# A change to a kernel

A Trainium2 kernel in Tile for eight cores. Each change is traced through the code before it is run; then its result is given, and at the end why.

## The inputs

From the reference program:

~~~python
D_MODEL = 2048
BATCH = 1
SEQ = 256
DEPTH = 1
CHUNK = 64
N_META = 16
EPS = 1e-6
D_SC = D_MODEL
SC_KERNEL = 3
MB_EXPAND = 2
D_INNER = MB_EXPAND * D_MODEL
MB_HEADDIM = 64
MB_HEADS = D_INNER // MB_HEADDIM
MB_GROUPS = 8
MB_STATE = 128
MB_CONV = 4
D_BC = MB_GROUPS * MB_STATE
D_XBC = D_INNER + 2 * D_BC
N_BRANCH = 2
D_FF = 5504
FFN_KERNEL = 3
IN_SIZES = (D_SC, D_SC, D_SC, D_INNER, D_XBC, MB_HEADS, N_BRANCH * D_MODEL)
D_IN_PROJ = 3 * D_SC + D_INNER + D_XBC + MB_HEADS + N_BRANCH * D_MODEL
kernel_name = "hybrid_shortconv_ssd_gated_block"
_drawn_inputs = setup_float32
def setup_float32(seed: int = 0) -> dict:
    key = jax.random.key(0)
    ks = jax.random.split(key, 24)
    f32 = jnp.float32
    nrm = lambda k, shape, s: jax.random.normal(k, shape, f32) * s
    x = nrm(ks[0], (BATCH, SEQ, D_MODEL), 1.0)
    meta_tokens = nrm(ks[1], (N_META, D_MODEL), 1.0)
    norm1_g = 1.0 + nrm(ks[2], (DEPTH, D_MODEL), 0.05)
    w_in = nrm(ks[3], (DEPTH, D_MODEL, D_IN_PROJ), D_MODEL ** -0.5)
    b_gate = nrm(ks[4], (DEPTH, N_BRANCH * D_MODEL), 0.1)
    sc_conv_w = nrm(ks[5], (DEPTH, SC_KERNEL, D_SC), SC_KERNEL ** -0.5)
    mb_conv_w = nrm(ks[6], (DEPTH, MB_CONV, D_XBC), MB_CONV ** -0.5)
    mb_conv_b = nrm(ks[7], (DEPTH, D_XBC), 0.01)
    dt0 = jnp.exp(jax.random.uniform(ks[8], (DEPTH, MB_HEADS), f32)
                  * (math.log(0.1) - math.log(0.001)) + math.log(0.001))
    dt_bias = dt0 + jnp.log(-jnp.expm1(-dt0))
    a_log = jnp.log(jax.random.uniform(ks[9], (DEPTH, MB_HEADS), f32, 1.0, 16.0))
    d_skip = 1.0 + nrm(ks[10], (DEPTH, MB_HEADS), 0.1)
    mb_norm_g = 1.0 + nrm(ks[11], (DEPTH, D_INNER), 0.05)
    w_a = nrm(ks[12], (DEPTH, D_SC, D_MODEL), D_SC ** -0.5)
    w_m = nrm(ks[13], (DEPTH, D_INNER, D_MODEL), D_INNER ** -0.5)
    w_o = nrm(ks[14], (DEPTH, D_MODEL, D_MODEL), D_MODEL ** -0.5)
    norm2_g = 1.0 + nrm(ks[15], (DEPTH, D_MODEL), 0.05)
    w_up = nrm(ks[16], (DEPTH, D_MODEL, 2 * D_FF), D_MODEL ** -0.5)
    ffn_conv_w = nrm(ks[17], (DEPTH, FFN_KERNEL, D_FF), FFN_KERNEL ** -0.5)
    ffn_conv_b = nrm(ks[18], (DEPTH, D_FF), 0.01)
    w_down = nrm(ks[19], (DEPTH, D_FF, D_MODEL), D_FF ** -0.5)
    normf_g = 1.0 + nrm(ks[20], (D_MODEL,), 0.05)
    return {"x": x, "meta_tokens": meta_tokens, "norm1_g": norm1_g, "w_in": w_in,
            "b_gate": b_gate, "sc_conv_w": sc_conv_w, "mb_conv_w": mb_conv_w,
            "mb_conv_b": mb_conv_b, "dt_bias": dt_bias, "a_log": a_log, "d_skip": d_skip,
            "mb_norm_g": mb_norm_g, "w_a": w_a, "w_m": w_m, "w_o": w_o, "norm2_g": norm2_g,
            "w_up": w_up, "ffn_conv_w": ffn_conv_w, "ffn_conv_b": ffn_conv_b,
            "w_down": w_down, "normf_g": normf_g}
def setup_float32(seed=0):
    import zlib
    import numpy as np
    out = dict(_drawn_inputs(seed))
    spreads = {}
    factors = {'mb_conv_b': 8.0, 'ffn_conv_b': 8.0}
    for name, (base, spread) in spreads.items():
        noise = np.random.default_rng([zlib.crc32(name.encode()), seed]).standard_normal(out[name].shape)
        drawn = base * np.exp(spread * noise) if base else spread * noise
        out[name] = __import__('jax').numpy.asarray(drawn.astype(out[name].dtype))
    for name, factor in factors.items():
        out[name] = (out[name] * factor).astype(out[name].dtype)
    return out
def setup_inputs():
    return {k: jnp.asarray(v).astype(jnp.bfloat16) for k, v in setup_float32(0).items()}
~~~

## The kernel

This version passes the check below.

~~~python
from contextlib import ExitStack
import concourse.bass as bass
from concourse import mybir
from concourse.masks import make_identity
C8 = ("core_a", "core_b", "hbm")
BF = mybir.dt.bfloat16
F32 = mybir.dt.float32
I32 = mybir.dt.int32
AL = mybir.AluOpType
AF = mybir.ActivationFunctionType
GROUPS = [list(range(8))]
EPS = 1e-6
D = 2048
KT = 16
def input_shard_spec():
    return {
        "w_a": (None, None, C8),
        "w_m": (None, None, C8),
        "w_o": (None, C8, None),
        "w_down": (None, C8, None),
        "sc_conv_w": (None, None, C8),
        "ffn_conv_w": (None, None, C8),
        "ffn_conv_b": (None, C8),
        "dt_bias": (None, C8),
        "a_log": (None, C8),
        "d_skip": (None, C8),
        "mb_norm_g": (None, C8),
    }
def kernel(tc, ins, outs):
    nc = tc.nc
    out = outs[0]
    V, S, P, T = nc.vector, nc.scalar, nc.gpsimd, nc.tensor
    es = ExitStack()
    with es:
        wp = es.enter_context(tc.sbuf_pool(name="wp", bufs=1))
        cp = es.enter_context(tc.sbuf_pool(name="cp", bufs=1))
        tp = es.enter_context(tc.sbuf_pool(name="tp", bufs=2))
        dp = es.enter_context(tc.tile_pool(name="dp", bufs=1, space=bass.MemoryType.DRAM))
        pp = es.enter_context(tc.psum_pool(name="pp", bufs=4))
        def acc():
            return pp.tile([128, 512], F32, name="acc", tag="acc", bufs=4)
        def tps(shape, dtype):
            return pp.tile(shape, dtype, name="tps", tag="tps", bufs=2)
        def tf(shape=(128, 288)):
            return tp.tile(list(shape), F32, name="tf", tag="tf", bufs=4)
        def tb(shape=(128, 288)):
            return tp.tile(list(shape), BF, name="tb", tag="tb", bufs=6)
        def yacc():
            return pp.tile([128, 512], F32, name="yps", tag="yps", bufs=2)
        def rsqrt(dst, x, t):
            V.tensor_scalar(dst.bitcast(I32), x.bitcast(I32), -0.5, 1597463007.0, AL.mult, AL.add)
            for _ in range(2):
                V.tensor_tensor(t, dst, dst, AL.mult)
                V.scalar_tensor_tensor(t, x, -0.5, t, AL.mult, AL.mult)
                V.scalar_tensor_tensor(dst, t, 1.5, dst, AL.add, AL.mult)
        def xchg(dst, src, stream, **kw):
            with tc.collective(replica_groups=GROUPS, shared_outs=[dst], sems=1, stream=stream) as cc:
                (recv,) = cc.sems
                inc = cc.remote_dma_broadcast_einops(dst, src, remote_sem=recv, **kw)
                cc.wait_inc(recv, inc, acquire=[dst])
        def bcast(dst, src, pat, stream):
            xchg(dst, src, stream, repeat=pat)
        def a2a(dst, src, pat, stream):
            xchg(dst, src, stream, rearrange=pat)
        def rsc(dst, src, stream, pat, **kw):
            with tc.collective(replica_groups=GROUPS, shared_outs=[dst], shared_ins=[src], sems=1, stream=stream) as cc:
                (recv,) = cc.sems
                inc = cc.remote_dma_broadcast_einops(dst, src, remote_sem=recv, reduce=pat, op=AL.add, **kw)
                cc.wait_inc(recv, inc, acquire=[dst], acquire_for_writing=[src])
        def kload(t, src, k0, k1, step):
            for q in range(k0, k1, step):
                nc.sync.dma_start(out=t[:, q:q + step, :], in_=src[:, q:q + step, :])
        def wtile(shape, name, off):
            return wp.tile(shape, BF, name=name, offset=off)
        EO = 93184
        xt = wtile([128, 2, D], "xt", EO)
        mt = wtile([16, D], "mt", EO + 8192)
        mq = wtile([16, D], "mq", 84992)
        sqa = wtile([128, D], "sqa", EO + 12288)
        nc.sync.dma_start(out=mt[:], in_=ins["meta_tokens"][:, :])
        def xload(b):
            for h in range(2):
                nc.sync.dma_start(out=xt[:, b, h * 1024:(h + 1) * 1024],
                                  in_=ins["x"][0, b * 128:(b + 1) * 128, h * 1024:(h + 1) * 1024])
        xload(0)
        r1 = cp.tile([128, 128], BF, name="r1")
        r2 = cp.tile([128, 128], BF, name="r2")
        V.memset(r1[:], 0.0)
        g1r = cp.tile([16, 128], BF, name="g1r")
        S.dma_start(out=g1r[:], in_=ins["norm1_g"][0].rearrange("(k p) -> k p", p=128))
        ident = cp.tile([128, 128], BF, name="ident")
        make_identity(nc, ident[:])
        epst = cp.tile([128, 1], F32, name="epst")
        V.memset(epst[:], EPS)
        dum = cp.tile([128, 1], F32, name="dum")
        S.activation(dum[:], epst[:], AF.Sqrt)
        ones = cp.tile([128, 128], BF, name="ones")
        V.memset(ones[:], 1.0)
        wdum = acc()
        for i in range(20):
            T.matmul(wdum[:, 0:128], ones[:], ones[:], start=True, stop=True)
        pid_s = nc.sync.partition_id()
        pid_g = nc.gpsimd.partition_id()
        mw, mb = ins["mb_conv_w"], ins["mb_conv_b"]
        P.dma_start(out=r1[24:28, :], in_=mb[0, bass.ds(pid_g * 512, 512)].rearrange("(j p) -> j p", p=128))
        for i in range(2):
            P.dma_start(out=r1[16 + 4 * i:20 + 4 * i, :], in_=mw[0, :, bass.ds(pid_g * 128 + 4096 + 1024 * i, 128)])
            P.dma_start(out=r1[28 + i:29 + i, :], in_=mb[0:1, bass.ds(pid_g * 128 + 4096 + 1024 * i, 128)])
        P.dma_start(out=r1[32:38, :], in_=ins["sc_conv_w"][0].rearrange("k (j p) -> (k j) p", p=128))
        P.dma_start(out=r1[38:42, :], in_=ins["mb_norm_g"][0].rearrange("(j p) -> j p", p=128))
        d8 = cp.tile([8, 3], BF, name="d8")
        for i, n in enumerate(("dt_bias", "a_log", "d_skip")):
            P.dma_start(out=d8[:, i:i + 1], in_=ins[n][0].rearrange("(h o) -> h o", o=1))
        wv = ins["w_in"][0].rearrange("(k p) c -> p k c", p=128)
        wxs = wtile([128, 16, 512], "wxs", 0)
        kload(wxs, wv[:, :, bass.ds(pid_s * 512 + 10240, 512)], 0, 8, 2)
        xload(1)
        kload(wxs, wv[:, :, bass.ds(pid_s * 512 + 10240, 512)], 8, 16, 2)
        def wload(name, off, n, col):
            t = wtile([128, 16, n], name, off)
            kload(t, wv[:, :, bass.ds(pid_s * n + col, n)], 0, 16, 4 if n == 256 else 8)
            return t
        for k in range(4):
            nc.sync.dma_start(out=r1[4 * k:4 * k + 4, :], in_=mw[0, k, bass.ds(pid_s * 512, 512)].rearrange("(j p) -> j p", p=128))
        wdt = wload("wdt", 40960, 8, 16384)
        wB = wload("wB", 44032, 128, 14336)
        wz = [wtile([128, 16, 256], "wz%d" % i, 52224 + 8192 * i) for i in range(2)]
        wvz = wv[:, :, bass.ds(pid_s * 512 + 6144, 512)]
        kload(wz[0], wvz[:, :, 0:256], 0, 16, 4)
        wC = wload("wC", 48128, 128, 15360)
        kload(wz[1], wvz[:, :, 256:512], 0, 16, 4)
        wc = wload("wc", 16384, 256, 2048)
        wh = wload("wh", 24576, 256, 4096)
        wb = wload("wb", 32768, 256, 0)
        wga = wload("wga", 68608, 256, 16448)
        wgm = wload("wgm", 76800, 256, 18496)
        ss = cp.tile([128, 24], F32, name="ss")
        rs = cp.tile([128, 4], F32, name="rs")
        xnT = wtile([128, 16, 272], "xnT", 136512)
        p1 = cp.tile([128, 58], F32, name="p1")
        V.memset(ss[:], 1.0)
        def sq_a(src, n, c, lo, hi):
            S.activation(sqa[0:n, lo:hi], src[:, lo:hi], AF.Square, accum_out=ss[0:n, c:c + 1])
        def sq_v(src, n, c, lo, hi):
            V.scalar_tensor_tensor(sqa[0:n, lo:hi], src[:, lo:hi], 1.0, src[:, lo:hi], AL.mult, AL.mult,
                                   accum_out=ss[0:n, c:c + 1])
        dgx = cp.tile([128, 2, 128], BF, name="dgx")
        def xtrans(b):
            for i, (k0, k1) in enumerate(((0, 4), (4, 7), (7, 11), (11, 14), (14, 16))):
                n = k1 - k0
                px = tps([128, 512], F32) if i in (2, 3) else yacc()
                px = px[:, 0:128 * n].rearrange("p (k t) -> p k t", t=128)
                for k in range(k0, k1):
                    T.matmul(px[:, k - k0, :], xt[:, b, k * 128:(k + 1) * 128], dgx[:, b, :], start=True, stop=True)
                dst = xnT[:, :, 16 + 128 * b:144 + 128 * b]
                if i % 2 == 1:
                    for k in range(k0, k1):
                        S.activation(dst[:, k], px[:, k - k0, :], AF.Copy, scale=p1[:, k:k + 1])
                else:
                    V.tensor_tensor(dst[:, k0:k1], px, p1[:, k0:k1].unsqueeze(2).to_broadcast([128, n, 128]), AL.mult)
        x0, x1 = xt[:, 0, :], xt[:, 1, :]
        ET = mybir.EngineType
        d8f = cp.tile([8, 4], F32, name="d8f")
        def root_s(i, c):
            S.activation(rs[:, i:i + 1], ss[:, c + 4:c + 5], AF.Sqrt, bias=epst[:], scale=1.0 / D)
        def root_v(i):
            V.reciprocal(rs[:, i:i + 1], rs[:, i:i + 1])
        def xdiag(b):
            V.tensor_scalar(dgx[:, b, :], ident[:], rs[:, 2 * b:2 * b + 1], None, AL.mult)
        def dummies(n):
            for i in range(n):
                T.matmul(wdum[:, 0:128], ones[:], ones[:], start=True, stop=True)
        with tc.manual_schedule(engines={ET.PE, ET.Activation, ET.DVE}):
            sq_a(mt[:], 16, 8, 0, 1024)
            V.scalar_tensor_tensor(mq[:, 0:1024], mt[:, 1024:2048], 1.0, mt[:, 1024:2048], AL.mult, AL.mult,
                                   accum_out=ss[0:16, 9:10])
            pg1 = tps([128, 16], BF)
            T.transpose(pg1[:], g1r[:], ident[0:16, 0:16])
            V.tensor_copy(p1[:, 0:16], pg1[:])
            V.tensor_reduce(ss[:, 12:13], ss[:, 8:10], mybir.AxisListType.X, AL.add)
            sq_a(x0, 128, 0, 0, 576)
            sq_v(x0, 128, 1, 576, 1024)
            root_s(1, 8)
            sq_a(x0, 128, 2, 1600, 2048)
            sq_v(x0, 128, 3, 1024, 1600)
            root_v(1)
            dg = cp.tile([16, 16], BF, name="dg")
            V.tensor_scalar(dg[:], ident[0:16, 0:16], rs[0:16, 1:2], None, AL.mult)
            V.tensor_reduce(ss[:, 4:5], ss[:, 0:4], mybir.AxisListType.X, AL.add)
            dummies(22)
            pm = tps([128, 16, 16], F32)
            for k in range(16):
                T.matmul(pm[:, k, :], mt[:, k * 128:(k + 1) * 128], dg[:], start=True, stop=True)
            root_s(0, 0)
            root_v(0)
            dummies(4)
            xdiag(0)
            V.tensor_tensor(xnT[:, :, 0:16], pm[:], p1[:, 0:16].unsqueeze(2).to_broadcast([128, 16, 16]), AL.mult)
            xtrans(0)
            sq_a(x1, 128, 16, 0, 512)
            sq_v(x1, 128, 17, 512, 1024)
            sq_a(x1, 128, 18, 1024, 1536)
            sq_v(x1, 128, 19, 1536, 2048)
            V.tensor_reduce(ss[:, 20:21], ss[:, 16:20], mybir.AxisListType.X, AL.add)
            root_s(2, 16)
            root_v(2)
            xdiag(1)
            pxs = [acc() for _ in range(4)]
            def xs_part(lo, hi, k0, k1):
                for k in range(k0, k1):
                    for j in range(4):
                        T.matmul(pxs[j][:, lo:hi], wxs[:, k, j * 128:(j + 1) * 128], xnT[:, k, lo:hi],
                                 start=k == 0, stop=k == 15)
            xs_part(0, 144, 0, 11)
            xtrans(1)
            xs_part(0, 144, 11, 16)
            pdt = tps([128, 512], F32)
            for k in range(16):
                g = 32 * (k % 4)
                T.matmul(pdt[g:g + 8, 0:272], wdt[:, k, :], xnT[:, k, :], start=k < 4, stop=k >= 12,
                         tile_position=(0, g))
            pt = tps([128, 128], BF)
            T.transpose(pt[:], r1[:], ident[:])
            V.tensor_copy(p1[:, 16:46], pt[:, 0:30])
            V.tensor_copy(p1[:, 48:58], pt[:, 32:42])
            xs_part(144, 272, 0, 4)
            for j in range(4):
                for k in range(4, 16):
                    T.matmul(pxs[j][:, 144:272], wxs[:, k, j * 128:(j + 1) * 128], xnT[:, k, 144:272],
                             start=False, stop=k == 15)
            V.memset(d8f[:], 0.0)
            identf = cp.tile([8, 8], F32, name="identf")
            V.tensor_copy(identf[:], ident[0:8, 0:8])
            blk = cp.tile([128, 8, 16], F32, name="blk")
            sel8 = cp.tile([128, 8], BF, name="sel8")
            V.tensor_tensor(sel8[:], ident[:, 0:8], ident[:, 32:40], AL.add)
            V.tensor_tensor(sel8[:], sel8[:], ident[:, 64:72], AL.add)
            t16 = cp.tile([128, 16], F32, name="t16")
            V.tensor_reduce(t16[:], ident[:].rearrange("p (c i) -> p i c", i=16), mybir.AxisListType.X, AL.add)
            selc = cp.tile([128, 8, 128], BF, name="selc")
            P.memset(selc[:], 0.0)
            sd = selc[:, 0, 0:16]
            sd = bass.AP(sd.tensor, sd.offset, [sd.ap[0], (144, 8), (1, 16)])
            V.tensor_copy(sd, t16[:].unsqueeze(1).to_broadcast([128, 8, 16]))
            V.tensor_copy(blk[:], t16[:].unsqueeze(1).to_broadcast([128, 8, 16]))
        spl = cp.tile([128, 272], BF, name="spl")
        P.memset(spl[:], 0.0)
        cmask = cp.tile([128, 272], BF, name="cmask")
        P.memset(cmask[:], 1.0)
        for o2, n in ((0, 128), (128, 128), (256, 16)):
            P.affine_select(out=cmask[:, o2:o2 + n], in_=cmask[:, o2:o2 + n], pattern=[[1, n]], compare_op=AL.is_ge, fill=0.0,
                            base=0, channel_multiplier=-1)
        sel = cp.tile([128, 8, 128], BF, name="sel")
        P.tensor_copy(sel[:], sel8[:].unsqueeze(2).to_broadcast([128, 8, 128]))
        xsT = cp.tile([128, 4, 272], BF, name="xsT")
        bct = cp.tile([128, 2, 272], BF, name="bct")
        def conv_silu(ps, dst, wi, wstep, bi):
            a = tf()
            S.activation(a[:, 0:272], ps, AF.Copy, scale=p1[:, wi + 3 * wstep:wi + 3 * wstep + 1])
            for k in (2, 1, 0):
                d = 3 - k
                V.scalar_tensor_tensor(a[:, d:272], ps[:, 0:272 - d], p1[:, wi + k * wstep:wi + k * wstep + 1], a[:, d:272],
                                       AL.mult, AL.add)
            S.activation(dst, a[:, 0:272], AF.Silu, bias=cbias[:, bi - 40:bi - 39])
        V.tensor_copy(d8f[:, 0:3], d8[:])
        S.activation(d8f[:, 3:4], d8f[:, 1:2], AF.Exp)
        dv = cp.tile([8, 272], F32, name="dv")
        du = cp.tile([8, 272], F32, name="du")
        dtT = cp.tile([8, 272], F32, name="dtT")
        acT = cp.tile([8, 272], F32, name="acT")
        one8 = cp.tile([8, 272], F32, name="one8")
        V.memset(one8[:], 1.0)
        V.tensor_scalar(dv[:], pdt[0:8, 0:272], d8f[:, 0:1], None, AL.add)
        for g in (32, 64, 96):
            V.tensor_tensor(dv[:], pdt[g:g + 8, 0:272], dv[:], AL.add)
        V.scalar_tensor_tensor(du[:], dv[:], -1.0, dv[:], AL.mult, AL.min)
        S.activation(du[:], du[:], AF.Exp)
        S.activation(du[:], du[:], AF.Ln, bias=1.0)
        cbias = cp.tile([128, 6], F32, name="cbias")
        S.activation(cbias[0:8, 0:6], du[:, 0:6], AF.Copy)
        S.activation(cbias[:], p1[:, 40:46], AF.Copy)
        V.scalar_tensor_tensor(dtT[:], dv[:], 0.0, du[:], AL.max, AL.add)
        V.tensor_scalar(dv[:], dtT[:], d8f[:, 3:4], -1.0, AL.mult, AL.mult)
        V.tensor_tensor_scan(acT[:], one8[:], dv[:], 0.0, AL.mult, AL.add)
        P.tensor_copy(spl[0:8, :], acT[:])
        P.tensor_tensor(du[:], acT[:], spl[0:8, :], AL.subtract)
        P.tensor_copy(spl[32:40, :], du[:])
        spm = cp.tile([8, 272], BF, name="spm")
        P.tensor_copy(spm[:], du[:])
        P.tensor_tensor(du[:], du[:], spm[:], AL.subtract)
        P.tensor_copy(spl[64:72, :], du[:])
        P.tensor_copy(r2[0:1, 0:1], spl[64:65, 0:1])
        P.memset(r2[:], 0.0)
        P.dma_start(out=r2[0:16, :], in_=ins["norm2_g"][0].rearrange("(k p) -> k p", p=128))
        for i in range(2):
            P.dma_start(out=r2[16 + 2 * i:18 + 2 * i, :],
                        in_=ins["b_gate"][0, bass.ds(pid_g * 256 + 2048 * i, 256)].rearrange("(j p) -> j p", p=128))
        fw, fb = ins["ffn_conv_w"], ins["ffn_conv_b"]
        for k in range(3):
            P.dma_start(out=r2[24 + 6 * k:29 + 6 * k, :], in_=fw[0, k, 0:640].rearrange("(j p) -> j p", p=128))
            P.dma_start(out=r2[29 + 6 * k:30 + 6 * k, 0:48], in_=fw[0, k:k + 1, 640:688])
        P.dma_start(out=r2[42:47, :], in_=fb[0, 0:640].rearrange("(j p) -> j p", p=128))
        P.dma_start(out=r2[47:48, 0:48], in_=fb[0:1, 640:688])
        halo = dp.tile([8, 2, D], BF, name="halo")
        P.dma_start(out=halo[0], in_=ins["meta_tokens"][14:16, :])
        P.dma_start(out=halo[1:8], in_=ins["x"][0, 0:112, :].rearrange("(s i) d -> s i d", i=16)[:, 14:16, :])
        gfr = cp.tile([8, 256], BF, name="gfr")
        P.dma_start(out=gfr[:], in_=ins["normf_g"].rearrange("(c f) -> c f", c=8))
        gsel = cp.tile([8, 8, 16], BF, name="gsel")
        P.tensor_copy(gsel[:], ident[0:8, 0:8].unsqueeze(2).to_broadcast([8, 8, 16]))
        xrT = cp.tile([128, 2, 16, 18], BF, name="xrT")
        xrs = []
        for b in range(2):
            xr = wp.tile([18, D], BF, name="xr%d" % b, offset=119040 + 4608 * b)
            P.tensor_copy(xr[0:1, 0:1], spl[64:65, 0:1])
            if b == 0:
                P.dma_start(out=xr[0:2, :], in_=halo[bass.ds(pid_g, 1)].rearrange("o i d -> (o i) d"))
                P.dma_start(out=xr[2:18, :], in_=ins["x"][0, bass.ds(pid_g * 16, 16), :])
            else:
                P.dma_start(out=xr[:], in_=ins["x"][0, bass.ds(pid_g * 16 + 126, 18), :])
            xrs.append(xr)
        for j in range(4):
            conv_silu(pxs[j][:, 0:272], xsT[:, j, :], 16 + j, 4, 40 + j)
        def proj(w, c0, lo, hi=272, ps=None):
            ps = ps or acc()
            for k in range(16):
                T.matmul(ps[:, 0:hi - lo], w[:, k, c0:c0 + 128], xnT[:, k, lo:hi], start=k == 0, stop=k == 15)
            return ps
        def xdt_prep():
            xdt = cp.tile([128, 3, 512], BF, name="xdt")
            pn01, pn2 = tps([128, 2, 512], BF), tps([128, 512], BF)
            for c in range(3):
                n = 128 if c < 2 else 16
                pn = pn01[:, c, :] if c < 2 else pn2[0:16]
                for j in range(4):
                    T.transpose(pn[:, j * 128:(j + 1) * 128], xsT[:, j, c * 128:c * 128 + n], ident[:])
                V.tensor_tensor(xdt[0:n, c, :].rearrange("p (h q) -> p h q", q=64), pn.rearrange("p (h q) -> p h q", q=64),
                                dts[c][0:n].unsqueeze(2).to_broadcast([n, 8, 64]), AL.mult)
            return xdt
        def prep():
            r8 = cp.tile([8, 64], F32, name="r8")
            V.memset(r8[:], 1.0)
            V.tensor_scalar(r8[:], r8[:], d8f[:, 2:3], None, AL.mult)
            pst = tps([128, 64], F32)
            pd8 = pst[0:64, 48:56]
            T.transpose(pd8, r8[:], identf[:])
            dsk = cp.tile([128, 4], F32, name="dsk")
            for i in range(2):
                V.tensor_copy(dsk[64 * i:64 * i + 64, :], pd8.rearrange("p (j t) -> p t j", t=2)[:, i, :])
            sc = cp.tile([128, 6, 8], F32, name="sc")
            V.memset(sc[:], 0.0)
            for i, src in enumerate((dtT, acT)):
                for c in range(2):
                    T.transpose(pst[:, 8 * (2 * i + c):8 * (2 * i + c) + 8], src[:, c * 128:(c + 1) * 128], identf[:])
                T.transpose(pst[0:16, 32 + 8 * i:40 + 8 * i], src[:, 256:272], identf[:])
            V.tensor_copy(sc[:, 0:4, :], pst[:, 0:32].rearrange("p (c h) -> p c h", h=8))
            V.tensor_copy(sc[0:16, 4:6, :], pst[0:16, 32:48].rearrange("p (c h) -> p c h", h=8))
            dts = [sc[:, 0, :], sc[:, 1, :], sc[:, 4, :]]
            nac = cp.tile([128, 6, 8], F32, name="nac")
            V.tensor_scalar(nac[:], sc[:], -1.0, None, AL.mult)
            nacs = [nac[:, 2, :], nac[:, 3, :], nac[:, 5, :]]
            return dts, nacs, dsk
        zz = cp.tile([128, 4, 258], BF, name="zz")
        with tc.manual_schedule(engines={ET.PE}):
            for i, w in enumerate((wB, wC)):
                ps = proj(w, 0, 0, ps=yacc())
                conv_silu(ps[:, 0:272], bct[:, i, :], 32 + 4 * i, 1, 44 + i)
                for j in range(2):
                    pz = proj(wz[i], j * 128, 14)
                    S.activation(zz[:, 2 * i + j, :], pz[:, 0:258], AF.Silu)
                    if (i, j) == (1, 0):
                        xdt = xdt_prep()
                if i == 0:
                    dts, nacs, dsk = prep()
        ya = cp.tile([128, 2, 258], BF, name="ya")
        def projg(w, c0, lo):
            ps = acc()
            for k in range(16):
                T.matmul(ps[:, 0:272 - lo], w[:, k, c0:c0 + 128], xnT[:, k, lo:272], start=k == 0, stop=k == 15)
                yield
            return ps
        def sconv():
            for j in range(2):
                pc = yield from projg(wc, j * 128, 12)
                csb = tb()
                S.activation(csb[:, 0:260], pc[:, 0:260], AF.Copy)
                ph = yield from projg(wh, j * 128, 12)
                u = tb()
                V.tensor_tensor(u[:, 0:260], ph[:, 0:260], csb[:, 0:260], AL.mult)
                cv = tf()
                S.activation(cv[:, 0:258], u[:, 2:260], AF.Copy, scale=p1[:, 52 + j:53 + j])
                V.scalar_tensor_tensor(cv[:, 0:258], u[:, 1:259], p1[:, 50 + j:51 + j], cv[:, 0:258], AL.mult, AL.add)
                V.scalar_tensor_tensor(cv[:, 0:258], u[:, 0:258], p1[:, 48 + j:49 + j], cv[:, 0:258], AL.mult, AL.add)
                pb = yield from projg(wb, j * 128, 14)
                V.tensor_tensor(ya[:, j, :], pb[:, 0:258], cv[:, 0:258], AL.mult)
        scg = sconv()
        def fill(n):
            for _ in range(n):
                next(scg, None)
        cbm = cp.tile([128, 432], BF, name="cbm")
        V.memset(cbm[:, 256:272], 0.0)
        y2 = cp.tile([128, 4, 258], BF, name="y2")
        mms = {}
        CH = ((0, 0, 128), (128, 128, 128), (256, 256, 16))
        YM = ((0, 0, 0, 128), (0, 272, 128, 144), (1, 128, 128, 128), (1, 416, 256, 16), (2, 256, 256, 16))
        def head(h):
            pa = tps([128, 512], F32)
            ee = tp.tile([128, 432], BF, name="ee", bufs=3)
            sg = tp.tile([128, 272], F32, name="sg", bufs=3)
            T.matmul(pa[:, 0:272], sel[0:96, h, :], spl[0:96, :], start=True, stop=True)
            for c, (o2, t0, n) in enumerate(CH):
                V.tensor_scalar(sg[:, o2:o2 + n], pa[:, t0:t0 + n], nacs[c][:, h:h + 1], 0.0, AL.add, AL.min)
            S.activation(ee[:, 272:416], pa[:, 128:272], AF.Exp, bias=nacs[0][:, h:h + 1])
            S.activation(ee[:, 416:432], pa[:, 256:272], AF.Exp, bias=nacs[1][:, h:h + 1])
            S.activation(ee[:, 0:272], sg[:], AF.Exp)
            mm = tp.tile([128, 432], BF, name="mm", bufs=4)
            V.tensor_tensor(mm[:], ee[:], cbm[:], AL.mult)
            mms[h] = mm
        sqs = {}
        def pair(j):
            yp = yacc()
            for i, (c, o2, t0, n) in enumerate(YM):
                ns = 128 if c < 2 else 16
                for g in (2 * j, 2 * j + 1):
                    q = 64 * (g % 2)
                    T.matmul(yp[q:q + 64, t0:t0 + n], xdt[0:ns, c, 64 * g:64 * g + 64], mms[g][0:ns, o2:o2 + n],
                             start=i < 2, stop=i in (0, 4))
            V.scalar_tensor_tensor(y2[:, j, :], xsT[:, j, 14:272], dsk[:, j:j + 1], yp[:, 14:272], AL.mult, AL.add)
            V.tensor_tensor(y2[:, j, :], y2[:, j, :], zz[:, j, :], AL.mult)
            sqs[j] = tb()
            S.activation(sqs[j][:, 0:258], y2[:, j, :], AF.Square)
        HV = ((0, 130), (130, 128))
        ym = [cp.tile([128, 4, HV[b][1]], BF, name="ym%d" % b) for b in range(2)]
        ymR = [wtile([128, 8, 4, HV[b][1]], "ymR%d" % b, EO + 8320 * b) for b in range(2)]
        def gnorm():
            pss = yacc()
            for j in range(4):
                T.matmul(pss[:, 0:258], ones[:], sqs[j][:, 0:258], start=j == 0, stop=j == 3)
            ry = tf()
            S.activation(ry[:, 0:258], pss[:, 0:258], AF.Sqrt, bias=epst[:], scale=1.0 / 512.0)
            V.reciprocal(ry[:, 0:258], ry[:, 0:258])
            for b, (lo, n) in enumerate(HV):
                s = slice(lo, lo + n)
                for j in range(4):
                    V.scalar_tensor_tensor(ym[b][:, j, :], y2[:, j, s], p1[:, 54 + j:55 + j], ry[:, s], AL.mult, AL.mult)
                bcast(ymR[b][:], ym[b][:], "R p a f -> S p R a f", "m%d" % b)
        with tc.manual_schedule(engines={ET.PE}):
            fill(8)
            pcb = tps([128, 512], F32)
            BT, CT = bct[:, 0, :], bct[:, 1, :]
            for c, (o2, n) in enumerate(((0, 128), (128, 128), (256, 16))):
                T.matmul(pcb[0:n, o2:o2 + n], BT[:, o2:o2 + n], CT[:, o2:o2 + n], start=True, stop=True)
            T.matmul(pcb[:, 272:416], BT[:, 0:128], CT[:, 128:272], start=True, stop=True)
            T.matmul(pcb[:, 416:432], BT[:, 128:256], CT[:, 256:272], start=True, stop=True)
            V.tensor_tensor(cbm[:, 0:256], pcb[:, 0:256], cmask[:, 0:256], AL.mult)
            V.tensor_tensor(cbm[0:16, 256:272], pcb[0:16, 256:272], cmask[0:16, 256:272], AL.mult)
            V.tensor_copy(cbm[:, 272:432], pcb[:, 272:432])
            head(0)
            fill(4)
            head(1)
            for h in range(2, 8):
                fill(9)
                head(h)
                if h % 2 == 1:
                    pair(h // 2 - 1)
            fill(18)
            pair(3)
            fill(10)
            gnorm()
            fill(100)
        yaA = wtile([128, 8, 2, 258], "yaA", 128256)
        bcast(yaA[:], ya[:], "R p a f -> S p R a f", "a")
        wa = wtile([128, 16, 256], "wa", 44032)
        kload(wa, ins["w_a"][0].rearrange("(k p) c -> p k c", p=128), 0, 16, 4)
        wm = wtile([128, 32, 256], "wm", 52224)
        kload(wm, ins["w_m"][0].rearrange("(k p) c -> p k c", p=128), 0, 32, 4)
        wo = wtile([128, 2, D], "wo", 84992)
        for h in range(2):
            kload(wo[:, :, h * 1024:(h + 1) * 1024], ins["w_o"][0].rearrange("(k p) c -> p k c", p=128)[:, :, h * 1024:(h + 1) * 1024], 0, 2, 1)
        p2 = cp.tile([128, 48], F32, name="p2")
        pt2 = tps([128, 128], BF)
        T.transpose(pt2[:], r2[:], ident[:])
        V.tensor_copy(p2[:, 0:16], pt2[:, 0:16])
        V.tensor_copy(p2[:, 20:48], pt2[:, 20:48])
        V.tensor_scalar(p2[:, 16:20], pt2[:, 16:20], 0.5, None, AL.mult)
        wup = []
        wuv = ins["w_up"][0].rearrange("(k p) c -> p k c", p=128)
        def wup_load(q, dep):
            t = wtile([128, 4, 1376], "wup%d" % q, 11008 * q)
            for h in range(2):
                for i in range(2):
                    if dep is not None and (q > 0 or h == 1):
                        V.tensor_copy(t[0:1, 2 * h, 688 * i:688 * i + 1], dep)
                    nc.sync.dma_start(out=t[:, 2 * h:2 * h + 2, 688 * i:688 * i + 688],
                                      in_=wuv[:, 4 * q + 2 * h:4 * q + 2 * h + 2, bass.ds(pid_s * 688 + 5504 * i, 688)])
            wup.append(t)
        wup_load(0, ym[1][0:1, 0, 0:1])
        wup_load(1, ym[1][0:1, 0, 0:1])
        for b in range(2):
            pr = tps([128, 16, 18], BF)
            for k in range(16):
                T.transpose(pr[:, k, :], xrs[b][:, k * 128:(k + 1) * 128], ident[0:18, 0:18])
            S.activation(xrT[:, b], pr[:], AF.Copy)
        tg = cp.tile([128, 4, 258], BF, name="tg")
        t1 = cp.tile([128, 2, 258], F32, name="t1")
        mix = cp.tile([128, 2, 258], BF, name="mix")
        recv1 = [wtile([128, 8, 288] if b == 0 else [128, 288], "recv1%d" % b, 109824 + 4608 * b) for b in range(2)]
        part = [wtile([128, 8, 16, 18], "part%d" % b, 119040 + 4608 * b) for b in range(2)]
        every = [wtile([128, 8, 16, 18], "every%d" % b, (136512, 128256)[b]) for b in range(2)]
        wd = wtile([128, 6, D], "wd", 44032)
        def wd_load(b, dep):
            for m in range(3 * b, 3 * b + 3):
                n = 128 if m < 5 else 48
                V.tensor_copy(wd[0:1, m, 0:1], dep)
                if m < 5:
                    nc.sync.dma_start(out=wd[:, m, :], in_=ins["w_down"][0, 128 * m:128 * m + n, :])
                else:
                    V.tensor_copy(wd[64:65, m, 0:1], dep)
                    for i in range(2):
                        nc.sync.dma_start(
                            out=wd[64 * i:64 * i + n, m, :].rearrange("p (c t f) -> p c t f", t=2, f=512)[:, :, i, :],
                            in_=ins["w_down"][0, 640:688, :].rearrange("p (c t f) -> p c t f", t=2, f=512)[:, :, i, :])
        hres = cp.tile([128, 2, 256], BF, name="hres")
        gf = cp.tile([128, 256], BF, name="gf")
        pgf = tps([128, 256], F32)
        T.matmul(pgf[:], gsel[:].rearrange("p c i -> p (c i)"), gfr[:], start=True, stop=True)
        S.activation(gf[:], pgf[:], AF.Copy)
        def norm2(b):
            hft = tf()
            hf = hft[:].rearrange("p (d t) -> p d t", t=18)
            if b == 0:
                pr = yacc()
                for r in range(8):
                    T.matmul(pr[:, 0:288], ident[:], recv1[b][:, r, :], start=r == 0, stop=r == 7)
                pr = pr[:, 0:288]
            else:
                pr = recv1[b][:]
            V.tensor_tensor(hf, pr.rearrange("p (d t) -> p d t", t=18), xrT[:, b], AL.add)
            sq = tb()
            S.activation(sq[:], hft[:], AF.Square)
            hb = tb()
            V.tensor_copy(hb[:, 0:256].rearrange("p (j c i) -> p c j i", j=2, c=8),
                          hf.rearrange("p (c j) t -> p c j t", j=2)[:, :, :, 2:18])
            yield
            p18 = tps([128, 18], F32)
            for k in range(16):
                T.matmul(p18[:], ones[:], sq[:, 18 * k:18 * k + 18], start=k == 0, stop=k == 15)
            hgt = tf()
            hg = hgt[:].rearrange("p (d t) -> p d t", t=18)
            V.tensor_tensor(hg, hf, p2[:, 0:16].unsqueeze(2).to_broadcast([128, 16, 18]), AL.mult)
            n18 = tp.tile([128, 3, 18], F32, name="n18")
            V.tensor_scalar(n18[:, 0, :], p18[:], 1.0 / D, EPS, AL.mult, AL.add)
            if b == 0:
                S.activation(n18[:, 1, :], n18[:, 0, :], AF.Sqrt)
                V.reciprocal(n18[:, 1, :], n18[:, 1, :])
            else:
                rsqrt(n18[:, 1, :], n18[:, 0, :], n18[:, 2, :])
            xn2 = tb()
            x3 = xn2[:].rearrange("p (d t) -> p d t", t=18)
            V.tensor_tensor(x3, hg, n18[:, 1, :].unsqueeze(1).to_broadcast([128, 16, 18]), AL.mult)
            bcast(every[b][:], x3, "R p d t -> S p R d t", "e%d" % b)
            if b == 0:
                wup_load(3, x3[0:1, 0, 0:1])
            yield
            pz = tps([128, 256], BF)
            for j in range(2):
                T.transpose(pz[:, j * 128:(j + 1) * 128], hb[:, j * 128:(j + 1) * 128], ident[:])
            S.activation(hres[:, b, :], pz[:], AF.Copy)
            yield
        def gate(b, q):
            lo, n = HV[b]
            pg = proj((wga, wgm)[q // 2], (q % 2) * 128, 14 + lo, 14 + lo + n, yacc() if (b, q) == (1, 0) else None)
            S.activation(tg[:, q, lo:lo + n], pg[:, 0:n], AF.Tanh, bias=p2[:, 16 + q:17 + q], scale=0.5)
        n2 = [norm2(0), norm2(1)]
        with tc.manual_schedule(engines={ET.PE}):
            for q in range(4):
                gate(0, q)
            for b, (lo, n) in enumerate(HV):
                s = slice(lo, lo + n)
                if b == 1:
                    for q in range(1, 4):
                        gate(1, q)
                    S.activation(dum[:], tg[:, 3, 257:258], AF.Sqrt, bias=epst[:], scale=0.0)
                    next(n2[0])
                for j in range(2):
                    pa = acc()
                    for k in range(16):
                        T.matmul(pa[:, 0:n], wa[:, k, j * 128:(j + 1) * 128], yaA[:, k // 2, k % 2, s], start=k == 0, stop=k == 15)
                    V.scalar_tensor_tensor(t1[:, j, s], tg[:, j, s], 1.0, pa[:, 0:n], AL.add, AL.mult)
                if b == 1:
                    next(n2[0])
                for j in range(2):
                    pm_ = acc()
                    for k in range(32):
                        T.matmul(pm_[:, 0:n], wm[:, k, j * 128:(j + 1) * 128], ymR[b][:, k // 4, k % 4, :], start=k == 0, stop=k == 31)
                    tm = tf()
                    V.scalar_tensor_tensor(tm[:, 0:n], tg[:, 2 + j, s], 1.0, pm_[:, 0:n], AL.add, AL.mult)
                    V.tensor_tensor(mix[:, j, s], tm[:, 0:n], t1[:, j, s], AL.add)
                if b == 0:
                    gate(1, 0)
                else:
                    next(n2[0])
                GR = [(d0, min(3, 16 - d0)) for d0 in range(0, 16, 3)]
                phs = [acc() if gi < 4 else yacc() for gi in range(6)]
                def wom(gi, d, j):
                    o = 130 * (d - GR[gi][0])
                    T.matmul(phs[gi][:, o:o + 130], wo[:, j, d * 128:(d + 1) * 128], mix[:, j, 128 * b:128 * b + 130],
                             start=j == 0, stop=j == 1)
                for gi, (d0, nd) in enumerate(GR):
                    wom(gi, d0, 0)
                for gi, (d0, nd) in enumerate(GR):
                    wom(gi, d0, 1)
                    for d in range(d0 + 1, d0 + nd):
                        wom(gi, d, 0)
                        wom(gi, d, 1)
                for gi, (d0, nd) in enumerate(GR):
                    ph_ = phs[gi]
                    a0 = ph_[:, 0:130]
                    src = bass.AP(a0.tensor, a0.offset, [a0.ap[0], (16, 8), (130, nd), (1, 18)])
                    if gi % 2 == 0:
                        V.tensor_scalar(part[b][:, :, d0:d0 + nd, :], src, 0.5, None, AL.mult)
                    else:
                        S.activation(part[b][:, :, d0:d0 + nd, :], src, AF.Copy, scale=0.5)
                if b == 0:
                    wup_load(2, part[0][0:1, 0, 15, 0:1])
                if b == 0:
                    a2a(recv1[b][:], part[b][:].rearrange("p s d t -> p s (d t)"), "R p S f -> S p R f", "r%d" % b)
                else:
                    rsc(recv1[b][:], part[b][:].rearrange("p s d t -> p s (d t)"), "r%d" % b, "R p S f -> S p f")
        fin = [wtile([128, D], "fin%d" % b, EO + 4096 * b) for b in range(2)]
        recvF = [wtile([128, 8, 256] if b else [128, 256], "recvF%d" % b, EO + 8192 + 4096 * b) for b in range(2)]
        gath = [wtile([128, D], "gath%d" % b, 119040 + 4096 * b) for b in range(2)]
        act = [tp.tile([128, 6, 128], BF, name="act") for b in range(2)]
        cyc = [0]
        def facc():
            cyc[0] += 1
            return yacc() if cyc[0] % 3 == 0 else acc()
        def up(b, ms):
            for m in ms:
                n = 128 if m < 5 else 48
                o = 0 if m < 5 else 64
                pu = facc()
                puv = pu[0:n, 0:144].rearrange("p (r t) -> p r t", t=18)
                pv = facc()
                pvv = pv[o:o + n, 0:128].rearrange("p (r t) -> p r t", t=16)
                def mu(k):
                    T.matmul(puv, wup[k // 4][:, k % 4, m * 128:m * 128 + n], every[b][:, :, k, :], start=k == 0, stop=k == 15)
                def mv(k):
                    T.matmul(pvv, wup[k // 4][:, k % 4, 688 + m * 128:688 + m * 128 + n],
                             every[b][:, :, k, 2:18], start=k == 0, stop=k == 15)
                if m < 5:
                    for k in range(16):
                        mu(k)
                    for k in range(16):
                        mv(k)
                else:
                    for k in range(16):
                        mu(k)
                        mv(k)
                uc = tf()[:, 0:128].rearrange("p (r t) -> p r t", t=16)
                V.tensor_scalar(uc[0:n], puv[:, :, 2:18], p2[0:n, 36 + m:37 + m], p2[0:n, 42 + m:43 + m], AL.mult, AL.add)
                V.scalar_tensor_tensor(uc[0:n], puv[:, :, 1:17], p2[0:n, 30 + m:31 + m], uc[0:n], AL.mult, AL.add)
                V.scalar_tensor_tensor(uc[0:n], puv[:, :, 0:16], p2[0:n, 24 + m:25 + m], uc[0:n], AL.mult, AL.add)
                th = tb()[:, 0:128].rearrange("p (r t) -> p r t", t=16)
                S.activation(th[0:n], uc[0:n], AF.Silu)
                if b == 1 and m == 5:
                    S.activation(dum[0:48], th[0:48, 7, 15:16], AF.Sqrt, bias=epst[0:48], scale=0.0)
                vs = pv[0:n, 0:128]
                if m == 5:
                    vt = tf()
                    S.activation(vt[0:n, 0:128], pv[o:o + n, 0:128], AF.Copy)
                    vs = vt[0:n, 0:128]
                V.tensor_tensor(act[b][0:n, m, :], vs, th[0:n].rearrange("p r t -> p (r t)"), AL.mult)
                if m == 5:
                    V.tensor_copy(act[b][64:64 + n, m, :], act[b][0:n, m, :])
        def dm(pf, b, c, m, start, stop, lo=0, hi=512):
            o, n = (64 * (c % 2), 48) if m == 5 else (0, 128)
            T.matmul(pf[:, 0:hi - lo], act[b][o:o + n, m, :], wd[o:o + n, m, c * 512 + lo:c * 512 + hi], start=start, stop=stop)
        def fx(b, c0, c1):
            lo, hi = 512 * c0, 512 * c1
            if b == 0:
                q = c0 // 2
                rsc(recvF[0][64 * q:64 * q + 64], fin[0][:, lo:hi], "f%d%d" % (b, c0),
                    "R (S i) (c f) -> S (c i) f", sizes={"i": 16, "f": 256})
            else:
                xchg(recvF[1][:, 2 * c0:2 * c1, :], fin[1][:, lo:hi], "f%d%d" % (b, c0),
                     rearrange="R (S i) (c f) -> S (R i) c f", sizes={"i": 16, "f": 256})
        def down(b):
            for q in range(2 - b):
                pf = [facc(), facc()]
                for i in range(2):
                    for m in range(5):
                        dm(pf[i], b, 2 * q + i, m, m == 0, False)
                for i in range(2):
                    dm(pf[i], b, 2 * q + i, 5, False, True)
                V.tensor_copy(fin[b][:, q * 1024:q * 1024 + 512], pf[0][:])
                S.activation(fin[b][:, q * 1024 + 512:q * 1024 + 1024], pf[1][:], AF.Copy)
                fx(b, 2 * q, 2 * q + 2)
            if b == 1:
                pf = [facc(), facc(), facc()]
                dm(pf[0], b, 2, 5, True, False)
                dm(pf[1], b, 3, 5, True, False, 0, 256)
                dm(pf[2], b, 3, 5, True, False, 256, 512)
                for m in range(5):
                    dm(pf[0], b, 2, m, False, m == 4)
                V.tensor_copy(fin[b][:, 1024:1536], pf[0][:])
                fx(b, 2, 3)
                for m in range(5):
                    dm(pf[1], b, 3, m, False, m == 4, 0, 256)
                    dm(pf[2], b, 3, m, False, m == 4, 256, 512)
                V.tensor_copy(fin[b][:, 1536:1792], pf[1][:, 0:256])
                S.activation(fin[b][:, 1792:2048], pf[2][:, 0:256], AF.Copy)
                fx(b, 3, 4)
        def final(b):
            ps = facc()
            T.matmul(ps[:, 0:256], ident[:], hres[:, b, :], start=True, stop=False)
            if b == 0:
                T.matmul(ps[:, 0:256], ident[:], recvF[0][:], start=False, stop=True)
            else:
                for c in range(6):
                    T.matmul(ps[:, 0:256], selc[:, c, :], recvF[1][:, c, :], start=False, stop=False)
                wps = tps([128, 512], F32)
                for _ in range(12):
                    T.matmul(wps[:, 0:128], ones[:], act[1][:, 0, :], start=True, stop=True)
                for c in range(6, 8):
                    T.matmul(ps[:, 0:256], selc[:, c, :], recvF[1][:, c, :], start=False, stop=c == 7)
            fsq = tf()[:, 0:256]
            fss = tp.tile([128, 4], F32, name="fss")
            S.activation(fsq, ps[:, 0:256], AF.Square, accum_out=fss[:, 0:1])
            yield
            pg = tf()[:, 0:256]
            V.tensor_tensor(pg, ps[:, 0:256], gf[:], AL.mult)
            p1_ = tps([128, 2], F32)
            T.matmul(p1_[:, 0:1], blk[:].rearrange("p c i -> p (c i)"), fss[:, 0:1], start=True, stop=True)
            if b == 1:
                S.activation(fss[:, 2:3], p1_[:, 0:1], AF.Sqrt, bias=epst[:], scale=1.0 / D)
                V.reciprocal(fss[:, 2:3], fss[:, 2:3])
            else:
                V.tensor_scalar(fss[:, 1:2], p1_[:, 0:1], 1.0 / D, EPS, AL.mult, AL.add)
                rsqrt(fss[:, 2:3], fss[:, 1:2], fss[:, 3:4])
            ob = tb()[:, 0:256]
            V.tensor_scalar(ob, pg, fss[:, 2:3], None, AL.mult)
            for q in range(2):
                xchg(gath[b][:, 1024 * q:1024 * q + 1024], ob[64 * q:64 * q + 64], "g%d%d" % (b, q),
                     repeat="R (c i) f -> S (R i) (c f)", sizes={"i": 16, "c": 4})
                nc.sync.dma_start(out=out[0, b * 128:(b + 1) * 128, 1024 * q:1024 * q + 1024],
                                  in_=gath[b][:, 1024 * q:1024 * q + 1024])
        f = [final(0), final(1)]
        with tc.manual_schedule(engines={ET.PE}):
            up(0, range(1))
            wd_load(0, act[0][0:1, 0, 0:1])
            up(0, range(1, 2))
            wd_load(1, act[0][0:1, 1, 0:1])
            next(n2[1])
            up(0, range(2, 3))
            next(n2[1])
            up(0, range(3, 6))
            next(n2[1])
            down(0)
            up(1, range(3))
            next(f[0])
            up(1, range(3, 4))
            next(f[0], None)
            up(1, range(4, 6))
            down(1)
            next(f[1])
            next(f[1], None)
~~~

## The check

Each version is built for the chip and then run in the instruction-level simulator with its race detector on. The run must end, and the outputs must be finite and agree with the reference within bounds. A version can fail by a data race, a semaphore race, a deadlock, NaN or inf, wrong values, a read of memory that it has not written, or a refusal by the build. The simulator fills memory that was never written with NaN and refuses most reads of bytes that still belong to an earlier tile. Tile gives a tile its slot at its first write; tiles of one tag take their slots in the order in which the code first writes them, while other ready work may be reordered; a deadlock over slots is found when the kernel is built.

## Change 1, to the kernel above

~~~diff
--- before.py
+++ after.py
@@ -264,6 +264,7 @@
             S.activation(dst, a[:, 0:272], AF.Silu, bias=cbias[:, bi - 40:bi - 39])
         V.tensor_copy(d8f[:, 0:3], d8[:])
         S.activation(d8f[:, 3:4], d8f[:, 1:2], AF.Exp)
+        S.activation(dum[0:8], d8f[:, 3:4], AF.Softplus)
         dv = cp.tile([8, 272], F32, name="dv")
         du = cp.tile([8, 272], F32, name="du")
         dtT = cp.tile([8, 272], F32, name="dtT")
@@ -273,13 +274,10 @@
         V.tensor_scalar(dv[:], pdt[0:8, 0:272], d8f[:, 0:1], None, AL.add)
         for g in (32, 64, 96):
             V.tensor_tensor(dv[:], pdt[g:g + 8, 0:272], dv[:], AL.add)
-        V.scalar_tensor_tensor(du[:], dv[:], -1.0, dv[:], AL.mult, AL.min)
-        S.activation(du[:], du[:], AF.Exp)
-        S.activation(du[:], du[:], AF.Ln, bias=1.0)
+        S.activation(dtT[:], dv[:], AF.Softplus)
         cbias = cp.tile([128, 6], F32, name="cbias")
-        S.activation(cbias[0:8, 0:6], du[:, 0:6], AF.Copy)
+        S.activation(cbias[0:8, 0:6], dtT[:, 0:6], AF.Copy)
         S.activation(cbias[:], p1[:, 40:46], AF.Copy)
-        V.scalar_tensor_tensor(dtT[:], dv[:], 0.0, du[:], AL.max, AL.add)
         V.tensor_scalar(dv[:], dtT[:], d8f[:, 3:4], -1.0, AL.mult, AL.mult)
         V.tensor_tensor_scan(acT[:], one8[:], dv[:], 0.0, AL.mult, AL.add)
         P.tensor_copy(spl[0:8, :], acT[:])
@@ -329,12 +327,15 @@
         def xdt_prep():
             xdt = cp.tile([128, 3, 512], BF, name="xdt")
             pn01, pn2 = tps([128, 2, 512], BF), tps([128, 512], BF)
+            pns = [pn01[:, 0, :], pn01[:, 1, :], pn2[0:16]]
             for c in range(3):
                 n = 128 if c < 2 else 16
-                pn = pn01[:, c, :] if c < 2 else pn2[0:16]
                 for j in range(4):
-                    T.transpose(pn[:, j * 128:(j + 1) * 128], xsT[:, j, c * 128:c * 128 + n], ident[:])
-                V.tensor_tensor(xdt[0:n, c, :].rearrange("p (h q) -> p h q", q=64), pn.rearrange("p (h q) -> p h q", q=64),
+                    T.transpose(pns[c][:, j * 128:(j + 1) * 128], xsT[:, j, c * 128:c * 128 + n], ident[:])
+            for c in range(3):
+                n = 128 if c < 2 else 16
+                V.tensor_tensor(xdt[0:n, c, :].rearrange("p (h q) -> p h q", q=64),
+                                pns[c].rearrange("p (h q) -> p h q", q=64),
                                 dts[c][0:n].unsqueeze(2).to_broadcast([n, 8, 64]), AL.mult)
             return xdt
         def prep():
@@ -344,15 +345,15 @@
             pst = tps([128, 64], F32)
             pd8 = pst[0:64, 48:56]
             T.transpose(pd8, r8[:], identf[:])
-            dsk = cp.tile([128, 4], F32, name="dsk")
-            for i in range(2):
-                V.tensor_copy(dsk[64 * i:64 * i + 64, :], pd8.rearrange("p (j t) -> p t j", t=2)[:, i, :])
             sc = cp.tile([128, 6, 8], F32, name="sc")
             V.memset(sc[:], 0.0)
             for i, src in enumerate((dtT, acT)):
                 for c in range(2):
                     T.transpose(pst[:, 8 * (2 * i + c):8 * (2 * i + c) + 8], src[:, c * 128:(c + 1) * 128], identf[:])
                 T.transpose(pst[0:16, 32 + 8 * i:40 + 8 * i], src[:, 256:272], identf[:])
+            dsk = cp.tile([128, 4], F32, name="dsk")
+            for i in range(2):
+                V.tensor_copy(dsk[64 * i:64 * i + 64, :], pd8.rearrange("p (j t) -> p t j", t=2)[:, i, :])
             V.tensor_copy(sc[:, 0:4, :], pst[:, 0:32].rearrange("p (c h) -> p c h", h=8))
             V.tensor_copy(sc[0:16, 4:6, :], pst[0:16, 32:48].rearrange("p (c h) -> p c h", h=8))
             dts = [sc[:, 0, :], sc[:, 1, :], sc[:, 4, :]]
@@ -372,6 +373,18 @@
                         xdt = xdt_prep()
                 if i == 0:
                     dts, nacs, dsk = prep()
+            cbm = cp.tile([128, 432], BF, name="cbm")
+            V.memset(cbm[:, 256:272], 0.0)
+            pcb = yacc()
+            BT, CT = bct[:, 0, :], bct[:, 1, :]
+            for c, (o2, n) in enumerate(((0, 128), (128, 128), (256, 16))):
+                T.matmul(pcb[0:n, o2:o2 + n], BT[:, o2:o2 + n], CT[:, o2:o2 + n], start=True, stop=True)
+            T.matmul(pcb[:, 272:416], BT[:, 0:128], CT[:, 128:272], start=True, stop=True)
+            T.matmul(pcb[:, 416:432], BT[:, 128:256], CT[:, 256:272], start=True, stop=True)
+            V.tensor_tensor(cbm[:, 0:256], pcb[:, 0:256], cmask[:, 0:256], AL.mult)
+            V.tensor_tensor(cbm[0:16, 256:272], pcb[0:16, 256:272], cmask[0:16, 256:272], AL.mult)
+            V.tensor_copy(cbm[:, 272:432], pcb[:, 272:432])
+        S.activation(dum[:], zz[:, 3, 257:258], AF.Exp)
         ya = cp.tile([128, 2, 258], BF, name="ya")
         def projg(w, c0, lo):
             ps = acc()
@@ -397,8 +410,6 @@
         def fill(n):
             for _ in range(n):
                 next(scg, None)
-        cbm = cp.tile([128, 432], BF, name="cbm")
-        V.memset(cbm[:, 256:272], 0.0)
         y2 = cp.tile([128, 4, 258], BF, name="y2")
         mms = {}
         CH = ((0, 0, 128), (128, 128, 128), (256, 256, 16))
@@ -445,18 +456,7 @@
                     V.scalar_tensor_tensor(ym[b][:, j, :], y2[:, j, s], p1[:, 54 + j:55 + j], ry[:, s], AL.mult, AL.mult)
                 bcast(ymR[b][:], ym[b][:], "R p a f -> S p R a f", "m%d" % b)
         with tc.manual_schedule(engines={ET.PE}):
-            fill(8)
-            pcb = tps([128, 512], F32)
-            BT, CT = bct[:, 0, :], bct[:, 1, :]
-            for c, (o2, n) in enumerate(((0, 128), (128, 128), (256, 16))):
-                T.matmul(pcb[0:n, o2:o2 + n], BT[:, o2:o2 + n], CT[:, o2:o2 + n], start=True, stop=True)
-            T.matmul(pcb[:, 272:416], BT[:, 0:128], CT[:, 128:272], start=True, stop=True)
-            T.matmul(pcb[:, 416:432], BT[:, 128:256], CT[:, 256:272], start=True, stop=True)
-            V.tensor_tensor(cbm[:, 0:256], pcb[:, 0:256], cmask[:, 0:256], AL.mult)
-            V.tensor_tensor(cbm[0:16, 256:272], pcb[0:16, 256:272], cmask[0:16, 256:272], AL.mult)
-            V.tensor_copy(cbm[:, 272:432], pcb[:, 272:432])
             head(0)
-            fill(4)
             head(1)
             for h in range(2, 8):
                 fill(9)
~~~

### Trace

**Step 1. Hunks in order.**
- Hunk 1 adds `S.activation(dum[0:8], d8f[:, 3:4], AF.Softplus)`: tile `dum` [128,1] F32, input [8,1].
- Hunk 2 replaces the min, Exp, Ln, max+add chain by `S.activation(dtT[:], dv[:], AF.Softplus)`. The first `cbias` write now reads `dtT`; `du` loses three writes.
- Hunk 3: `xdt_prep` issues all 12 transposes first, then three multiplies (tag `tps`, two slots).
- Hunk 4: in `prep`, the `dsk` copies move behind the six transposes into `pst`.
- Hunk 5: `cbm` and the five `pcb` matmuls move to the end of the first block that orders PE alone; `pcb` moves from tag `tps` to `yps`. A `dum` Exp that reads `zz` follows.
- Hunks 6 and 7 remove the old `cbm`/`pcb` code and `fill(8)`, `fill(4)`.

**Step 2. Softplus mathematics.** The old path was max(dv,0) + ln(1+exp(min(-dv,dv))). As min(-x,x) = -|x|, that is softplus(x). The new line writes the same quantity from `dv`, so the values agree if the function evaluates normally. With `dt_bias` giving dt between 0.001 and 0.1, small results near 0.001 arise; even ln(1+e^x) in fp32 has absolute error near 1e-7, about 1e-4 relative. The preload's argument is exp(a_log), between about 1 and 16, so it does not overflow. No wrong value follows from the formula.

**Step 3. Is Softplus a legal function?** The Trainium skill's ScalarE page lists Relu, Gelu, Silu, Sigmoid, Tanh, Exp, Ln, Sqrt, Square and an ellipsis. It neither names Softplus nor excludes it. The passing code never uses it. If the enum or the tables lack it, the build stops at this line. The page also warns that a function missing from the active set gives garbage, but that a load is normally placed before each activation that needs one; the `dum` line looks like an early trigger for that load. Printed lines do not decide this, so it stays open as the main risk. Operands themselves are legal: SBUF fp32 in and out, 8 partitions.

**Step 4. Initialisation and hazards of hunk 2.** Who writes `dtT` before its first read? The Softplus covers [8,272], all that is read by `cbias` (0:6), by `V.tensor_scalar(dv[:], dtT[:], ...)` and by `prep`. `dv` is filled by one add plus three quadrant adds over 0:272 before Softplus, and is overwritten afterwards by the scaled product; that write-after-read is between tracked tiles. `cbias[0:8,0:6]` is overwritten whole by the next copy from `p1[:, 40:46]`, as before. `du` is now first written by `P.tensor_tensor(du[:], acT[:], spl[0:8, :], AL.subtract)`, a full write, before `spl[32:40]` reads it. Nothing unwritten is read.

**Step 5. `tps` slots in `xdt_prep`.** Could holding both tiles until the multiplies block? First-write order in the block: `pst` (i=0), then `pn01`, then `pn2`, then in the second block the `pa` tiles. `pst` is released by the two `sc` copies and the `dsk` copies, all VectorE work that needs only PE transposes already ahead. `pn01` is [128,2,512] bf16 = 2048 B, one bank; `pn2` uses 1024 B of the other slot. The transposes need `xsT` and `ident`, not the multiplies. Then `pa` of `head(0)` waits for the c=0 and c=1 multiplies, which need `dts` from `prep`, already traced. No cycle.

Shapes: `pns[0]` and `pns[1]` are [128,512], `pns[2]` is [16,512]. For c=2 the input is [128,16], transposed into [16,128]. The multiply covers exactly n rows. Each transpose writes 128 contiguous bf16 elements from an even position, so the whole-word rule holds.

**Step 6. `pst` order.** `pd8` lies in columns 48:56 on 64 partitions, and later transposes write 0:48. Does a later start destroy `pd8`? By the Trainium skill's PSUM page the flag clears bits, not data, and nothing accumulates there. The delayed `dsk` reads get the same numbers. `sc[:, 0:4]` reads columns 0:32, written on 128 partitions; `sc[0:16, 4:6]` reads 16 written rows. This closes.

**Step 7. `pcb` in `yps`.** The block's `yacc()` order is wB projection, wC projection, `pcb`, with two slots. `pcb` takes a slot once the wB `conv_silu` has read its tile; that reader needs `cbias`, not later PE work. The first product needs `bct[:,0]` and `bct[:,1]`, both written by `conv_silu` for i=0 and i=1, traced earlier. The next `yps` user is `pair(0)`, after the three `cbm` writes free the tile.

Coverage: c=0 and c=1 fill columns 0:256; c=2 fills rows 0:16 of 256:272; the other two fill 272:416 and 416:432 on 128 rows. Reads are 0:256 on all rows, 256:272 on 16 rows, 272:432 on all. The other rows of `cbm[:,256:272]` come from the memset. All matmuls are single start/stop groups on disjoint columns, so cleared bits do no harm. VectorE takes one PSUM input and SBUF `cmask`, which Pool wrote earlier in the code.

**Step 8. The `dum` Exp.** Input `zz[:, 3, 257:258]` is written when i=1, j=1 by `zz[:, 2 * i + j, :]`, width 258, so column 257 exists. Output is full `dum` [128,1]; later users only overwrite it.

**Step 9. Does the fill count still finish `sconv`?** The generator has 2·3·16 = 96 yields, so 97 `next` calls finish it. Six `fill(9)` give 54, plus 18 and 10 is 82, and `fill(100)` passes 97. Thus `ya` is complete before `bcast(yaA[:], ya[:], ...)`. At 82 calls, `pb` for j=1 has two matmuls issued in an `acc` bank while `gnorm` uses `yps`: different banks, no lost bits.

**Step 10. `tb` slots with the new interleave.** Calls 17, 33, 65 and 81 write csb0, u0, csb1, u1. First-write order becomes csb0 (h=3), sqs0, u0 (h=5), sqs1, sqs2 (h=7, call 54), csb1, sqs3, u1. At u1 the live tiles are four `sqs` and csb1: five of six slots. Even if u1 waited for sqs0, the `gnorm` matmuls depend on the `sqs` tiles and not on u1; `pb` takes a different `acc` slot from `ph`. No cycle. `mm` keeps four slots: mm0..mm3 are live before `pair(0)`, as scheduled. `head(0)` without fills needs only `spl`, `sel`, `nacs`, `cbm`, all coded earlier.

**Step 11. Weighing.** Dataflow, banks and slots close for every moved piece. The riskiest new access is the longer-held `pn01`/`pn2` pair, closed by two `tps` slots and the multiplies that depend on the transposes and on `prep`. The remaining doubt is whether Softplus exists for build and simulator; the deliberate preload suggests an available table, but no printed line confirms it. A pass is forecast, with a build refusal as the alternative.

Verdict before the run: it passes the check (chance of passing: 66 in 100).

### Result

The version passed the check.

## Why change 1 passed

A near version read memory that it had not written, or went out of bounds:

~~~text
concourse.bass_interp.WorkerFailure: Worker process crashed during simulation: 1 (exit code 1), 2 (exit code 1), 3 (exit code 1), 4 (exit code 1), 5 (exit code 1), 6 (exit code 1), 7 (exit code 1), 8 (exit code 1)
Worker 1 raised RuntimeError: Attempt to read data for sbuf tensor bct_542 (id: 45) accessed memory that's uninitialized
(The other workers' errors are in this exception's `raised`, and on stderr.)
~~~

From that version to this one:

~~~diff
--- before.py
+++ after.py
@@ -372,17 +372,17 @@
                     if (i, j) == (1, 0):
                         xdt = xdt_prep()
-                    cbm = cp.tile([128, 432], BF, name="cbm")
-                    V.memset(cbm[:, 256:272], 0.0)
-                    pcb = yacc()
-                    BT, CT = bct[:, 0, :], bct[:, 1, :]
-                    for c, (o2, n) in enumerate(((0, 128), (128, 128), (256, 16))):
-                        T.matmul(pcb[0:n, o2:o2 + n], BT[:, o2:o2 + n], CT[:, o2:o2 + n], start=True, stop=True)
-                    T.matmul(pcb[:, 272:416], BT[:, 0:128], CT[:, 128:272], start=True, stop=True)
-                    T.matmul(pcb[:, 416:432], BT[:, 128:256], CT[:, 256:272], start=True, stop=True)
-                    V.tensor_tensor(cbm[:, 0:256], pcb[:, 0:256], cmask[:, 0:256], AL.mult)
-                    V.tensor_tensor(cbm[0:16, 256:272], pcb[0:16, 256:272], cmask[0:16, 256:272], AL.mult)
-                    V.tensor_copy(cbm[:, 272:432], pcb[:, 272:432])
                 if i == 0:
                     dts, nacs, dsk = prep()
+            cbm = cp.tile([128, 432], BF, name="cbm")
+            V.memset(cbm[:, 256:272], 0.0)
+            pcb = yacc()
+            BT, CT = bct[:, 0, :], bct[:, 1, :]
+            for c, (o2, n) in enumerate(((0, 128), (128, 128), (256, 16))):
+                T.matmul(pcb[0:n, o2:o2 + n], BT[:, o2:o2 + n], CT[:, o2:o2 + n], start=True, stop=True)
+            T.matmul(pcb[:, 272:416], BT[:, 0:128], CT[:, 128:272], start=True, stop=True)
+            T.matmul(pcb[:, 416:432], BT[:, 128:256], CT[:, 256:272], start=True, stop=True)
+            V.tensor_tensor(cbm[:, 0:256], pcb[:, 0:256], cmask[:, 0:256], AL.mult)
+            V.tensor_tensor(cbm[0:16, 256:272], pcb[0:16, 256:272], cmask[0:16, 256:272], AL.mult)
+            V.tensor_copy(cbm[:, 272:432], pcb[:, 272:432])
         S.activation(dum[:], zz[:, 3, 257:258], AF.Exp)
         ya = cp.tile([128, 2, 258], BF, name="ya")
~~~

The moved score block could most easily have broken on `bct`. Its matmuls read both halves: `BT, CT = bct[:, 0, :], bct[:, 1, :]`. Each half has one writer, `conv_silu(ps[:, 0:272], bct[:, i, :], 32 + 4 * i, 1, 44 + i)`, so half 1 exists only after the pass with i=1.

In this version `cbm = cp.tile(...)` and the five matmuls stand behind the whole `for i, w in enumerate((wB, wC))` loop. Both writes are then earlier in the code, and Tile makes the matmuls wait for them.

In the near version the same lines stood inside the loops, before `if i == 0:`. During i=0 they read `CT` before any instruction had written it; in Python loops like these, Tile draws a read's dependency only to a write already traced. The message names that tile: "sbuf tensor bct_542 ... uninitialized". The differing lines move that block and nothing else; that half 1 was the unwritten part is read from the code, since the message gives no index.

The rule, from the code's order and the message: in Python loops like these, a read follows only writes already traced.

The new `pcb = yacc()` also closes: its two `yps` predecessors are freed by `conv_silu`, and `pair(0)` comes after the `cbm` writes.

The trace in hindsight. The forecast was right. Step 7 decided it: both `bct` halves "traced earlier". Step 10's order was recounted: "csb0 (h=3), sqs0, u0 (h=5), sqs1". Calls before `head(h)` for h=2 to 7 total 9, 18, 27, 36, 45, 54, and `u0` comes at call 33, inside the fill for h=5 (28 to 36), so before `pair(1)` as stated; `csb0` at call 17 falls in the fill for h=3 (10 to 18) and "sqs1, sqs2 (h=7, call 54)" puts `sqs1` at h=5 and `sqs2` at h=7, and the code gives sqs0 at h=3, sqs1 at h=5, sqs2 at h=7. That order therefore stands on recount, as do 96 yields and 82 calls. Step 3's open doubt, whether `AF.Softplus` is accepted, is settled for the build and simulator; on the chip: not run.

To carry over. When a block of reads is moved into or next to a loop whose passes each write one slice of a tile, check that every slice it reads is written by code standing before it on the first trip.
